# A change to a kernel

A Trainium2 kernel in raw Bass. Each change is traced through the code before it is run; then its result is given, and at the end why.

## The inputs

From the reference program:

~~~python
D_MODEL = 1024
BATCH = 1
SEQ = 256
DEPTH = 4
GRID_W = 64
CTX_LEN = 256
N_MIXERS = 3
EPS = 1e-6
NEG_INF = -1e30
ROPE_BASE = 10000.0
ADA_STD = 0.02
A_HEADS = 16
A_KV_HEADS = 4
A_HEAD_DIM = 64
A_WINDOW = 128
A_BLOCK = 128
A_WIDTH = A_HEADS * A_HEAD_DIM
A_KV_WIDTH = A_KV_HEADS * A_HEAD_DIM
A_IN = 2 * A_WIDTH + 2 * A_KV_WIDTH
B_HEADS = 8
B_NOPE = 128
B_ROPE = 64
B_VDIM = 128
B_Q_RANK = 256
B_KV_RANK = 128
B_BLOCK = 128
B_WIDTH = B_HEADS * B_VDIM
B_IN = B_Q_RANK + B_KV_RANK + B_ROPE + B_WIDTH
C_HEADS = 4
C_QK_DIM = 128
C_V_DIM = 256
C_QK_WIDTH = C_HEADS * C_QK_DIM
C_WIDTH = C_HEADS * C_V_DIM
C_CONV = 5
C_CHUNK = 128
C_IN = 2 * C_QK_WIDTH + 3 * C_WIDTH + 4 * C_HEADS
F_BIAS = 3.0
DEPTH_2 = 1
ATTN_HEADS = 8
ATTN_HD = 64
ATTN_WIDTH = ATTN_HEADS * ATTN_HD
DILATED_PATTERNS = ((128, 1), (512, 4), (2048, 16))
ATTN_BLOCK = 128
DN_HEADS = 4
DN_KD = 128
DN_VD = 128
DN_QK_WIDTH = DN_HEADS * DN_KD
DN_V_WIDTH = DN_HEADS * DN_VD
CONV_K = 4
DN_CHUNK = 64
def setup_inputs(seed=0):
    out = dict(first_inputs(seed))
    for name, value in second_inputs(seed + 1).items():
        if name != "x":
            out[name + "_2"] = value
    return out
def setup_inputs(seed=0):
    import zlib
    import numpy as np
    out = dict(_drawn_inputs(seed))
    spreads = {}
    factors = {'l0_sink': 8.0,
     'l1_g_qa': 3.266,
     'l3_sink': 8.0,
     'norm1_w_2': 4.444,
     'dt_bias_2': 4.01,
     'dn_norm_w_2': 7.798,
     'b_router_2': 64.0,
     'b1_2': 64.0,
     'b2_2': 64.0,
     'norm2_w_2': 8.0}
    for name, (base, spread) in spreads.items():
        noise = np.random.default_rng([zlib.crc32(name.encode()), seed]).standard_normal(out[name].shape)
        drawn = base * np.exp(spread * noise) if base else spread * noise
        out[name] = jnp.asarray(drawn.astype(out[name].dtype))
    for name, factor in factors.items():
        out[name] = (out[name] * factor).astype(out[name].dtype)
    return out
~~~

## The kernel

This version passes the check below. Parts that the changes do not touch are left out, as marked.

~~~python
from contextlib import ExitStack
import concourse.bass as bass
from concourse import mybir
F32 = mybir.dt.float32
I32 = mybir.dt.int32
U32 = mybir.dt.uint32
ALU = mybir.AluOpType
ACT = mybir.ActivationFunctionType
AX = mybir.AxisListType.X
P = 128
D = 1024
KT = D // P
LAT = 256
CTX = 256
TOK = LAT + CTX
TT = TOK // P
CH = 512
# ... lines 18 to 22 left out
        self.sem, self.base = sem, 0
# ... lines 24 to 29 left out
        self.sem, self.n = sem, 0
# ... lines 31 to 36 left out
class WeightStream:
# ... lines 38 to 40 left out
    def add(self, name, w, cuts=None):
        self.first[name] = len(self.chunks)
        rows, cols = w.shape
# ... lines 44 to 50 left out
    def view(self, n):
        src, kt = self.chunks[n]
        cols = src.shape[2]
# ... lines 54 to 63 left out
def constant_tables():
# ... lines 65 to 67 left out
    tabs = {}
# ... lines 69 to 90 left out
    for b in (1, 2, 4, 8, 16, 32, 64):
        low = ((r // b) % 2 == 1) & (c // b == r // b - 1)
        tabs[f"low{b}T"] = low.T
# ... lines 94 to 100 stand in the diff
    at, n = {}, 0
    for k, v in tabs.items():
        at[k] = (n, n + v.shape[1])
        n += v.shape[1]
    return np.concatenate([np.asarray(v, np.float32) for v in tabs.values()], 1), at
VECTOR_ROWS = [
# ... lines 107 to 116 left out
def layers_and_experts_kernel(nc, t, consts_at, out):
    ctx = ExitStack()
    with ctx:
# ... lines 120 to 123 left out
        XT = sb("XT", [P, KT, TOK])
        HT = sb("HT", [P, KT, TOK])
        RING_N = SLOTS * KT * CH
        ARENA_N = 22656
        BIG = sb("BIG", [P, RING_N + ARENA_N])
        PW = sb("PW", [P, 4096])
# ... lines 130 to 136 left out
        GAIN = sb("GAIN", [P, KT, 2])
# ... lines 138 to 140 left out
        SM = sb("SM", [P, 720])
# ... lines 142 to 146 left out
            def take(self, *shape):
                n = 1
                for s in shape:
                    n *= s
                v = BIG[:, RING_N + self.at:RING_N + self.at + n]
                self.at += n
                assert self.at <= ARENA_N, self.at
                names = "abcd"[:len(shape)]
                return v.rearrange(f"p ({' '.join(names)}) -> p {' '.join(names)}",
                                   **dict(zip(names, shape))) if len(shape) > 1 else v
        YT = BIG[:, RING_N:RING_N + KT * TOK].rearrange("p (k t) -> p k t", k=KT)
        SQ = BIG[:, RING_N + KT * TOK:RING_N + 2 * KT * TOK].rearrange("p (k t) -> p k t", k=KT)
        PS = ctx.enter_context(nc.psum_tensor("PS", [P, 8, 512], F32))
# ... lines 160 to 162 left out
        ident, ones = const("ident"), const("ones")
# ... lines 164 to 166 left out
        for r, rows in enumerate(VECTOR_ROWS):
# ... lines 168 to 212 left out
        S = {n: sem(n) for n in names}
# ... lines 214 to 238 left out
            def copy(self, act, b):
                act.wait_ge(chunk_used.sem, self.ring + b + 1)
                nc.scalar.copy(self.rows, self.sums(b)).then_inc(S["rows_copied"].sem, 1)
# ... lines 242 to 248 left out
            def take(self, dve, b):
                dve.wait_ge(*at("columns_ready", b + 1))
                turned = self.sums(b)[:, 0:12].rearrange("p (q h s) -> p q h s", q=2, h=2)
                for q in range(2):
                    pick = slice(2 * b + q, KT + 2 * b + q + 1, KT)
                    ins = nc.vector.tensor_tensor(modulation(0)[:, pick, :], turned[:, q, :, 0:2],
                                                  col("l0_b_ada")[:, pick].unsqueeze(2).to_broadcast([P, 2, 2]), ALU.add)
                    if q == 0:
                        dve_chain.add(ins)
                ins.then_inc(S["columns_taken"].sem, 1)
# ... lines 259 to 277 left out
            def rows_of(self, j, half):
                return self.places[j][half].rearrange("p k n -> p (k n)").rearrange("p (m d) -> p m d", d=D)
# ... lines 280 to 364 left out
        def norm_rows(dve, tok, rows=range(KT)):
# ... lines 366 to 646 left out
                        nc.vector.tensor_tensor(YT[:, m, CONTEXT], YT[:, m, LATENT], XT[:, m, LATENT], ALU.mult).then_inc(S["d_ready"].sem, 1)
# ... lines 648 to 667 left out
        def attention(units, scale, score, value, mask_of, sink, gate, together=True, parts=1):
# ... lines 669 to 745 left out
                    def copies(i):
                        n = len(units[i][2]) * P
                        if i >= 2:
                            act.wait_ge(*at("heads_ready", i - 1))
                        for h in range(2):
                            act.wait_ge(*at("probs_turned", 2 * i + h + 1))
                            nc.scalar.copy(turned[:, i % 2, h, 0:n], PS[:, 4 + h, 0:n]).then_inc(S["turned_copied"].sem, 1)
# ... lines 753 to 1212 left out
        def memory_layer():
            H, DV = 4, 256
# ... lines 1215 to 1230 left out
            def take(*shape):
                n = 1
                for x in shape:
                    n *= x
                v = SM[:, small[0]:small[0] + n]
                small[0] += n
                names = "abcd"[:len(shape)]
                return v if len(shape) == 1 else v.rearrange(f"p ({' '.join(names)}) -> p {' '.join(names)}",
                                                             **dict(zip(names, shape)))
# ... lines 1240 to 1344 left out
                            S["d_ready"].sem, 1)
# ... lines 1346 to 1446 left out
                    tt(u, ig, cum, ALU.subtract).then_inc(S["d_ready"].sem, 1)
# ... lines 1448 to 1517 left out
            with nc.Block() as block:
# ... lines 1519 to 1548 left out
                                S["d_ready"].sem, 1)
# ... lines 1550 to 1642 left out
                def _(dve):
# ... lines 1644 to 1697 left out
                    nc.vector.scalar_tensor_tensor(gate_of(0, H - 1), gated(0, H - 1), 1.0, gated(0, H - 1), ALU.mult, ALU.mult,
                                                   accum_out=ss[:, H - 1:H]).then_inc(S["squares_ready"].sem, 1)
# ... lines 1700 to 1764 left out
        w_router = BIG[:, 12 * 2048:12 * 2048 + KT * 32].rearrange("p (k e) -> p k e", k=KT)
        token_rms, token_rstd = SM[:, 700:702], SM[:, 702:704]
# ... lines 1767 to 1773 stand in the diff
            H = 4
# ... lines 1775 to 1783 left out
            def take(*shape):
                n = 1
                for x in shape:
                    n *= x
                v = SM[:, small[0]:small[0] + n]
                small[0] += n
                names = "abcd"[:len(shape)]
                return v if len(shape) == 1 else v.rearrange(f"p ({' '.join(names)}) -> p {' '.join(names)}",
                                                             **dict(zip(names, shape)))
# ... lines 1793 to 1913 left out
                            nc.scalar.activation(g, ex, ACT.Ln, bias=1.0).then_inc(S["d_ready"].sem, 1)
                            nc.scalar.activation(t2[:, 0, :], bcast("A_log_2"), ACT.Exp).then_inc(S["d_ready"].sem, 1)
                            nc.scalar.activation(beta, ba[:, :, 0:4], ACT.Sigmoid).then_inc(S["d_ready"].sem, 1)
# ... lines 1917 to 2052 left out
                            S["d_ready"].sem, 1)
# ... lines 2054 to 2096 left out
            with nc.Block() as block:
# ... lines 2098 to 2187 left out
                                ins.then_inc(S["d_ready"].sem, 1)
# ... lines 2189 to 2237 left out
                    def copies(i):
                        if i >= 2:
                            act.wait_ge(*at("heads_ready", i - 1))
                        act.wait_ge(*at("probs_turned", i + 1))
                        nc.scalar.copy(turned[:, i % 2, :, 0:width(i)], PS[:, 1, :].rearrange("p (h k) -> p h k", h=2)[:, :, 0:width(i)]).then_inc(
                            S["turned_copied"].sem, 1)
# ... lines 2244 to 2293 left out
                def _(dve):
# ... lines 2295 to 2350 left out
                    dve_chain.link(dve, nc.vector.scalar_tensor_tensor(y[:, 7, :], o_[:, 7, :], 1.0, o_[:, 7, :], ALU.mult, ALU.mult,
                                                                       accum_out=rs[:, 7:8]))
# ... lines 2353 to 2375 left out
                         ("probs_turned", N), ("turned_copied", N), ("heads_ready", N), ("heads_taken", N)):
                S[n].passed(k)
# ... lines 2378 to 2383 stand in the diff
            rest = [12 * 2048 + KT * E]
            def take(buf, at, *shape):
                n = 1
                for x in shape:
                    n *= x
                v = buf[:, at[0]:at[0] + n]
                at[0] += n
                names = "abcd"[:len(shape)]
                return v if len(shape) == 1 else v.rearrange(f"p ({' '.join(names)}) -> p {' '.join(names)}",
                                                             **dict(zip(names, shape)))
            htok = take(BIG, rest, 2, D)
            bias1 = take(BIG, rest, 256)
            bias2 = take(BIG, rest, D)
            scores_by = take(BIG, rest, LAT)
            onehot, placed = take(BIG, rest, 2, K, E), take(BIG, rest, 2, K, E)
# ... lines 2399 to 2429 stand in the diff
            i8 = take(SM, sm, 2, 8).bitcast(U32)
            spare = [0]
            heavy, light, heavy_rank, light_rank, key, own = (take(PW, spare, E) for _ in range(6))
            key_of, blocks_of, some_of = (take(PW, spare, 1) for _ in range(3))
            later = take(PW, spare, 2, E)
            ranks = take(PW, spare, 3, E)
            count = ranks[:, 0, :]
# ... lines 2437 to 2445 stand in the diff
            square_sums, sums, rms, rstd = take(SM, sm, 4), take(SM, sm, 2), take(SM, sm, 2), take(SM, sm, 2)
            ending = {n: ctx.enter_context(nc.semaphore(n)) for n in (
# ... lines 2448 to 2453 stand in the diff
                    return eng.value_load(plan[3:4, 0:1], min_val=LAT * K // SLOT, max_val=MAX_BLOCKS)
                @block.sync
                def _(sp):
# ... lines 2457 to 2484 left out
                    for n in range(2):
                        for g in range(2):
                            half = slice(g * 512, g * 512 + 512)
# ... lines 2488 to 2491 left out
                def _(act):
# ... lines 2493 to 2497 left out
                    nc.scalar.copy(scores_by, PS[:, 0, 0:LAT]).then_inc(S["e_ready"].sem, 1)
                    act.wait_ge(*at("square_sum_ready", 1))
                    nc.scalar.activation(token_rms, PS[:, 7, 0:2], ACT.Sqrt, bias=const("eps"), scale=1.0 / D).then_inc(S["rms_ready"].sem, 1)
# ... lines 2501 to 2523 stand in the diff
                    copy_gains(0)
                    nc.scalar.activation(square_sums[:, 1:2], ones[:, 0:1], ACT.Sigmoid)
# ... lines 2526 to 2548 stand in the diff
                        nc.scalar.activation(rms[:, n:n + 1], sums[:, n:n + 1], ACT.Sqrt, bias=const("eps"), scale=1.0 / D).then_inc(
                            ending["last_rms_ready"], 1)
                    nc.scalar.activation(rms[:, 0:1], ones[:, 0:1], ACT.Sqrt)
                    act.wait_ge(ending["tile_scattered"], 1)
                    square_half(0)
                    act.wait_ge(ending["half_weighed"], 1)
                    square_half(1)
                    act.wait_ge(ending["tile_scattered"], 2)
                    square_half(2)
                    root_of_tile(0)
                    act.wait_ge(ending["half_weighed"], 3)
                    square_half(3)
                    root_of_tile(1)
                    for n in range(2):
                        act.wait_ge(ending["half_weighed"], 2 * n + 2)
                        act.wait_ge(ending["rstd_known"], n + 1)
# ... lines 2565 to 2567 left out
                def _(pe):
                    def router_products(rows):
                        for k in rows:
                            g = 32 * (k % 4)
                            ins = nc.tensor.matmul(PS[g:g + E, 0, 0:LAT], w_gained[:, k, :], XT[:, k, LATENT], start=(k < 4), stop=(k >= 4),
                                                   skip_group_check=True)
# ... lines 2574 to 2615 left out
                    pe.wait_ge(*at("d_ready", 3))
                    turn_gains(1)
                    pe.wait_ge(*at("a_ready", 2))
                    nc.tensor.matmul(PS[:, 6, 0:E], ones, sel[:, 0, :], start=True, stop=False)
                    nc.tensor.matmul(PS[:, 6, 0:E], ones, sel[:, 1, :], start=False, stop=True)
# ... lines 2621 to 2641 stand in the diff
                        if not piecewise:
                            pe.wait_ge(loop["xt_copied"], i * KT + KT)
                        for c in range(8):
                            if piecewise:
# ... lines 2646 to 2655 stand in the diff
                            if beside is not None:
                                beside(c)
                    def gather_next(i):
                        pe.wait_ge(loop["pick_ready"], i + 3)
                        gather()
                    def scatter_last(i):
# ... lines 2662 to 2664 left out
                        scatter(1).then_inc(loop["scattered"], 1)
                    def spread_places(r):
                        for k in range(K):
                            row = E + r * K + k
                            ins = nc.tensor.matmul(PS[:, 4 + k // 2, k % 2 * LAT:k % 2 * LAT + LAT], ident[0:E + 2 * K, row:row + 1].to_broadcast([E + 2 * K, P]),
# ... lines 2670 to 2703 stand in the diff
                            pe.wait_ge(loop["gains_copied"], 1)
                            nc.tensor.matmul(PS[:, 7, 2 * P:2 * P + 2 * E], ones[0:E, :], flat(later[0:E, :, :]), start=True, stop=True).then_inc(
                                loop["order_ready"], 1)
                        if c == 1:
                            pe.wait_ge(loop["plan_ready"], 1)
                            nc.tensor.transpose(PS[0:5, 7, 0:P], plan_by, ident).then_inc(loop["plan_turned"], 1)
# ... lines 2710 to 2719 left out
                    pe.wait_ge(loop["gates_copied"], 1)
                    pe.wait_ge(loop["gate_clipped"], 1)
                    pe.wait_ge(steps, 5)
                    spread_places(0)
# ... lines 2724 to 2748 stand in the diff
                    for a in range(2):
                        scatter(a).then_inc(ending["tile_scattered"], 1)
                @block.vector
                def _(dve):
                    norm_gain(dve, 4, "norm2_w_2", 1, part=1)
                    def link(ins):
# ... lines 2755 to 2761 stand in the diff
                    def add_square(k):
# ... lines 2763 to 2802 left out
                    tt(gates, v8[:, :, 0:K], v8[:, :, 0:1].to_broadcast([P, 2, K]), ALU.subtract).then_inc(S["a_ready"].sem, 1)
                    link(ts(slot, const("slot_col"), 0.0, None, ALU.add))
                    dve.wait_ge(*at("b_ready", 1))
                    link(nc.vector.tensor_copy(flat(ranks), PS[:, 6, 0:3 * E]))
# ... lines 2807 to 2812 stand in the diff
                                                    dest[:, n, :].unsqueeze(2).to_broadcast([P, K, SLOT]), ALU.is_equal).then_inc(steps, 1)
                        dve.wait_ge(steps, done(2))
                        nc.vector.tensor_scalar(dest, dest, -float(SLOT), None, ALU.add).then_inc(steps, 1)
                        nc.vector.tensor_reduce(pick[:, 0, :], eq[:, 0, :, :].rearrange("p k s -> p s k"), AX, ALU.add).then_inc(steps, 1)
                        nc.vector.tensor_reduce(pick[:, 1, :], eq[:, 1, :, :].rearrange("p k s -> p s k"), AX, ALU.add).then_inc(
                            loop["pick_ready"], 1)
                    link(ts(blocks, count, 0.0, None, ALU.is_gt))
                    link(nc.vector.memset(blocks[:, 0:2], 1.0))
# ... lines 2821 to 2826 stand in the diff
                    link(tt(light, some, heavy, ALU.subtract))
# ... lines 2828 to 2852 left out
                    nc.vector.tensor_copy(plan[0:5, :], PS[0:5, 7, 0:P]).then_inc(loop["plan_copied"], 1)
# ... lines 2854 to 2863 left out
                    nc.vector.tensor_tensor(gates_known, gates, gsum.unsqueeze(2).to_broadcast([P, 2, K]), ALU.mult).then_inc(loop["gates_ready"], 1)
                    dve.wait_ge(loop["gates_ready"], 1)
                    for n in range(2):
                        link(nc.vector.tensor_tensor(placed[:, n, :, :], onehot[:, n, :, :],
# ... lines 2868 to 2874 stand in the diff
                        nc.vector.tensor_scalar(gate_, PS[:, 4, :], 7.0, None, ALU.min).then_inc(loop["gate_clipped"], 1)
                        dve.wait_ge(used, i * 12 + 8)
                        nc.vector.tensor_scalar(up, PS[:, 5, :], 7.0, -7.0, ALU.min, ALU.max).then_inc(steps, 1)
# ... lines 2878 to 2898 stand in the diff
                    for r, dst in enumerate((drow, grow)):
                        for h in range(2):
                            dve.wait_ge(loop["places_ready"], 2 * r + h + 1)
# ... lines 2902 to 2930 stand in the diff
                                                ALU.add).then_inc(ending["tile_summed"], 1)
                    def invert(n):
                        dve.wait_ge(ending["last_rms_ready"], n + 1)
                        nc.vector.reciprocal(rstd[:, n:n + 1], rms[:, n:n + 1]).then_inc(ending["rstd_known"], 1)
                    def scale_half(n):
                        dve.wait_ge(ending["rstd_known"], n + 1)
                        nc.vector.tensor_scalar(out_rows[:, n, 0:512], out_rows[:, n, 0:512], rstd[:, n:n + 1], None, ALU.mult).then_inc(
                            ending["half_normed"], 1)
                    dve.wait_ge(ending["tile_scattered"], 1)
                    weigh(1)
                    dve.wait_ge(ending["half_summed"], 1)
                    weigh(0)
                    dve.wait_ge(ending["tile_scattered"], 2)
                    weigh(3)
                    add_halves(0)
                    dve.wait_ge(ending["half_summed"], 3)
                    weigh(2)
                    invert(0)
                    dve.wait_ge(ending["half_weighed"], 2)
# ... lines 2950 to 2965 left out
def kernel(**inputs):
# ... lines 2967 to 2972 left out
    def give(name, a):
        arrays[f"in_{name}"] = a
        aps[name] = nc.dram_tensor(f"in_{name}", a.shape, _mybir.dt.from_np(a.dtype), kind="ExternalInput").ap()
    inputs = {name: _np.ascontiguousarray(a) for name, a in inputs.items()}
    packed = {name for r in VECTOR_ROWS for name, _ in r} | {name for name, _ in BROADCAST}
    rows = [_np.concatenate([inputs[name].reshape(k, P) for name, k in r]) for r in VECTOR_ROWS]
    rows = _np.stack([_np.concatenate([r, _np.zeros((P - len(r), P), r.dtype)]) for r in rows])
    give("vector_columns", _np.ascontiguousarray(rows.transpose(2, 0, 1)))
# ... lines 2981 to 2988 stand in the diff
        if name.endswith("_2") and a.ndim > 1:
            a = a.reshape(a.shape[1:])
        if name in ADA:
            first = FIRST_COLUMNS[ADA.index(name)]
            columns = a[:, first * CH:].T.reshape(-1, CH // P, P, D)
# ... lines 2994 to 3008 left out
~~~

## The check

Each version is built for the chip and then run in the instruction-level simulator with its race detector on. The run must end, and the outputs must be finite and agree with the reference within bounds. A version can fail by a data race, a semaphore race, a deadlock, NaN or inf, wrong values, a read of memory that it has not written, or a refusal by the build. The simulator fills memory that was never written with NaN and refuses most reads of bytes that still belong to an earlier tile.

## Change 1, to the kernel above

~~~diff
--- before.py
+++ after.py
@@ -94,7 +94,7 @@
         if b == 1:
             tabs["low1"] = low
     tabs["slot_row"] = np.broadcast_to(np.arange(64), (P, 64))
-    tabs["slot_col"] = (p % 64)[:, None]
+    tabs["slot_col"] = (p % 32)[:, None] + np.array([0, 32])
     tabs["expert_row"] = np.broadcast_to(np.arange(32), (P, 32))
     tabs["quarters"] = p[:, None] % 32 == np.arange(32)
     tabs["partition"] = p[:, None]
@@ -1767,7 +1767,7 @@
         hybrid_squares = PW[:, 2 * TOK:2 * TOK + KT * LAT].rearrange("p (k t) -> p k t", k=KT)
         def lay_residual(n):
             for j in range(4):
-                ins = nc.tensor.matmul(PS[:, n, j * P:(j + 1) * P], XT[:, n % 2 * 4 + j, n // 2 * P:(n // 2 + 1) * P], ident,
+                ins = nc.tensor.matmul(PS[:, n, j * P:(j + 1) * P], XT[:, 2 * n + j % 2, j // 2 * P:(j // 2 + 1) * P], ident,
                                        start=(j == 0), stop=False, is_transpose=True, skip_group_check=True)
             return ins
         def hybrid_mixer():
@@ -2378,6 +2378,7 @@
         hybrid_mixer()
         def routed_experts():
             E, K, SLOT, F = 32, 4, 64, 1024
+            PART = 32
             MAX_BLOCKS = LAT * K // SLOT + E
             W = expert_weights
             bias_landed = ctx.enter_context(nc.semaphore("expert_bias_landed"))
@@ -2399,31 +2400,31 @@
             by_token = take(BIG, rest, 2, E + 2 * K)
             gates_of, dest0, gates_known = by_token[:, :, 0:E], by_token[:, :, E:E + K], by_token[:, :, E + K:E + 2 * K]
             gates_by = take(BIG, rest, LAT)
-            gain_split = take(BIG, rest, 512)
+            gain_split = take(BIG, rest, 256)
             gain_rows = take(BIG, rest, D)
-            xg = take(BIG, rest, 512)
+            xturned = take(BIG, rest, 2, KT, PART)
             norm_rows = take(BIG, rest, D)
             pw = [0]
             gate_, up, sig, act_ = (take(PW, pw, 512) for _ in range(4))
-            xt, at_, ys = take(PW, pw, 4, 2, SLOT), take(PW, pw, 4, 2, SLOT), take(PW, pw, 512)
+            xt, at_, ys = take(PW, pw, 2, KT, PART), take(PW, pw, 2, KT, PART), take(PW, pw, 512)
             eq = take(PW, pw, 2, K, SLOT)
             hbuf, hat = HT[:].rearrange("p k t -> p (k t)"), [0]
             drow, grow, eq2 = (take(hbuf, hat, K, LAT) for _ in range(3))
-            pick, spread = take(hbuf, hat, 2, SLOT), take(hbuf, hat, LAT)
+            pick, spread = take(hbuf, hat, 2, SLOT), take(hbuf, hat, 2, LAT)
             w_gained, w_shifted = (PW[:, n * KT * E:(n + 1) * KT * E].rearrange("p (k e) -> p k e", k=KT) for n in range(2))
             shift_sums, shift_scores = PW[:, 2 * KT * E:2 * KT * E + E], PW[:, 2 * KT * E + E:2 * KT * E + 2 * E]
             gained, shift = GAIN[:, :, 0:1], modulation(4)[:, 3 * KT:4 * KT, :]
             def product(m):
                 return PS[:, m, 0:LAT] if m < 6 else PS[:, m - 2, LAT:2 * LAT]
             def load_bias1(sp, e):
-                sp.dma_start(bias1[0:P:8, :], t["b1_rows"][e, :, :].rearrange("o r c -> (o r) c")).then_inc(bias_landed, 16)
+                sp.dma_start(bias1[0:P:16, :], t["b1_rows"][e, :, :].rearrange("o r c -> (o r) c")).then_inc(bias_landed, 16)
             def flat(x):
                 return x.rearrange("p a b -> p (a b)")
             sm = [0]
             lg, sel = take(SM, sm, 2, E), take(SM, sm, 2, E)
             v8, gates, idx = take(SM, sm, 2, 8), take(SM, sm, 2, K), take(SM, sm, 2, K)
             gsum, blocks, pend, pos = take(SM, sm, 2), take(SM, sm, E), take(SM, sm, E), take(SM, sm, 2, E)
-            dest, slot, tmp = take(SM, sm, 2, K), take(SM, sm, 1), take(SM, sm, E)
+            dest, slot, tmp = take(SM, sm, 2, K), take(SM, sm, 2), take(SM, sm, E)
             some, rank, scratch = take(SM, sm, E), take(SM, sm, E), take(SM, sm, E)
             plan_by = take(SM, sm, 5)
             plan = take(SM, sm, P).bitcast(I32)
@@ -2437,9 +2438,9 @@
             used = ctx.enter_context(nc.semaphore("expert_chunk_used"))
             steps = ctx.enter_context(nc.semaphore("block_steps"))
             loop = {n: ctx.enter_context(nc.semaphore(n)) for n in (
-                "pick_ready spread_ready gathered gathered_copied gate_summed gate_clipped sigmoid_ready act_ready act_turned "
-                "act_copied y_copied scattered bias_used ranked order_ready plan_ready plan_turned plan_copied gate_exp_ready gates_ready gates_spread "
-                "last_rows_ready gains_copied first_blocks_ready places_ready places_copied gates_turned gates_copied bias2_scaled gather_turned xt_copied "
+                "pick_ready spread_ready gathered gate_summed gate_clipped sigmoid_ready act_ready act_turned "
+                "y_copied scattered bias_used ranked order_ready plan_ready plan_turned plan_copied gate_exp_ready gates_ready gates_spread "
+                "last_rows_ready gains_copied first_blocks_ready places_ready places_copied gates_turned gates_copied bias2_scaled bias2_added gather_turned xt_copied "
                 "router_scaled shift_summed squares_gathered".split())}
             first_blocks = take(SM, sm, 1).bitcast(I32)
             out_rows, squares = htok, take(PW, [0], 4, 512)
@@ -2448,6 +2449,8 @@
                 "tile_scattered half_summed half_weighed tile_summed last_rms_ready rstd_known half_normed other_half_normed half_stored".split())}
             first = ws.first["w_out_2"]
             done, n_plain = tile_signals([None, None, None, first, None, None, None, first + 1])
+            def sums_of(half):
+                return PS[:, half % 2 * 2:half % 2 * 2 + 2, half // 2 * 256:half // 2 * 256 + 256]
             with nc.Block() as block:
                 def trips(eng):
                     eng.wait_ge(loop["plan_copied"], 1)
@@ -2501,23 +2504,22 @@
                     act.wait_ge(*at("inverse_ready", 1))
                     for n, bank in enumerate((1, 2, 3, 0)):
                         act.wait_ge(*at("transposed", n + 1))
-                        nc.scalar.activation(htok[:, bank // 2, bank % 2 * 512:bank % 2 * 512 + 512], PS[:, bank, :], ACT.Copy,
-                                             scale=token_rstd[:, bank // 2:bank // 2 + 1]).then_inc(S["d_ready"].sem, 1)
+                        for a in range(2):
+                            ins = nc.scalar.activation(htok[:, a, bank * 256:bank * 256 + 256], PS[:, bank, a * 256:a * 256 + 256], ACT.Copy,
+                                                       scale=token_rstd[:, a:a + 1])
+                        ins.then_inc(S["d_ready"].sem, 1)
                     def copy_gains(g):
                         act.wait_ge(*at("transposed", 6 - g))
-                        nc.scalar.copy(gain_split[64 * g:64 * g + 64, :], PS[64 * g:64 * g + 64, 7, :])
+                        for q in (2 * g, 2 * g + 1):
+                            rows = slice(PART * q, PART * q + PART)
+                            nc.scalar.copy(gain_split[rows, :], PS[rows, 7, q % 2 * 256:q % 2 * 256 + 256])
                         nc.scalar.copy(gain_rows[:, g * 512:g * 512 + 512], PS[:, 7, :]).then_inc(loop["gains_copied"], 1)
-                    def copy_gathered(i):
-                        act.wait_ge(loop["gathered"], i + 1)
-                        nc.scalar.copy(xg, PS[:, 6, :]).then_inc(loop["gathered_copied"], 1)
                     def copy_turned(i):
                         act.wait_ge(loop["gather_turned"], i + 1)
-                        turned = PS[:, 6, :].rearrange("p (j g s) -> p j g s", j=4, g=2)
                         for k in range(KT):
-                            nc.scalar.activation(xt[:, k % 4, k // 4, :], turned[:, k % 4, k // 4, :], ACT.Identity, bias=shift[:, k, :],
+                            nc.scalar.activation(xt[:, :, k, :], xturned[:, :, k, :], ACT.Identity, bias=shift[:, k, :],
                                                  scale=gained[:, k, :]).then_inc(loop["xt_copied"], 1)
                     copy_gains(1)
-                    copy_gathered(0)
                     copy_turned(0)
                     act.wait_ge(*at("a_ready", 3))
                     nc.scalar.activation(gates, gates, ACT.Exp).then_inc(loop["gate_exp_ready"], 1)
@@ -2526,23 +2528,16 @@
                     def sigmoid(i):
                         act.wait_ge(loop["gate_clipped"], i + 1)
                         nc.scalar.activation(sig, gate_, ACT.Sigmoid, scale=1.702).then_inc(loop["sigmoid_ready"], 1)
-                    def copies(i):
-                        act.wait_ge(loop["act_turned"], i + 1)
-                        nc.scalar.copy(at_, PS[:, 7, :].rearrange("p (j g s) -> p j g s", j=4, g=2)).then_inc(loop["act_copied"], 1)
                     act.wait_ge(loop["gates_turned"], 1)
                     nc.scalar.copy(gates_by[0:E + 2 * K, :], PS[0:E + 2 * K, 7, 0:LAT]).then_inc(loop["gates_copied"], 1)
                     n = trips(act)
                     sigmoid(0)
-                    copy_gathered(1)
-                    copies(0)
                     copy_turned(1)
                     with act.Fori(1, n) as i:
                         sigmoid(i)
-                        copies(i)
-                        copy_gathered(i + 1)
                         copy_turned(i + 1)
                     def square_half(bank):
-                        nc.scalar.activation(squares[:, bank, :], PS[:, bank, :], ACT.Square, accum_out=square_sums[:, bank:bank + 1]).then_inc(
+                        nc.scalar.activation(squares[:, bank, :].rearrange("p (b x) -> p b x", b=2), sums_of(bank), ACT.Square, accum_out=square_sums[:, bank:bank + 1]).then_inc(
                             ending["half_summed"], 1)
                     def root_of_tile(n):
                         act.wait_ge(ending["tile_summed"], n + 1)
@@ -2621,21 +2616,25 @@
                     nc.tensor.matmul(PS[:, 6, E:2 * E], const("before"), sel[:, 0, :], start=True, stop=True)
                     nc.tensor.matmul(PS[:, 6, 2 * E:3 * E], const("before"), sel[:, 1, :], start=True, stop=False)
                     nc.tensor.matmul(PS[:, 6, 2 * E:3 * E], ones, sel[:, 0, :], start=False, stop=True).then_inc(S["b_ready"].sem, 1)
+                    def rows_of(g):
+                        return slice(PART * g, PART * g + PART)
+                    def part_of(bank, g, u):
+                        return PS[rows_of(g), bank, u * 256:u * 256 + 256]
                     def gather():
                         for a in range(2):
-                            for g in range(2):
-                                ins = nc.tensor.matmul(PS[64 * g:64 * g + 64, 6, :], pick[:, a, :], htok[:, a, g * 512:g * 512 + 512],
-                                                       start=(a == 0), stop=(a == 1))
+                            for u in range(2):
+                                for g in range(4):
+                                    features = htok[:, a, :].rearrange("p (k q r) -> p k q r", q=4, r=PART)[:, :, g, :]
+                                    ins = nc.tensor.matmul(part_of(6, g, u).rearrange("p (k r) -> p k r", r=PART),
+                                                           pick[:, a, u * PART:u * PART + PART], features, start=(a == 0 and u == 0),
+                                                           stop=(a == 1), tile_position=(0, PART * g), skip_group_check=True)
                         ins.then_inc(loop["gathered"], 1)
-                    def turn_gathered(i):
-                        pe.wait_ge(loop["gathered_copied"], i + 1)
-                        for j in range(4):
-                            ins = nc.tensor.transpose(PS[:, 6, j * P:(j + 1) * P], xg[:, j * P:(j + 1) * P], ident)
-                        ins.then_inc(loop["gather_turned"], 1)
                     def scatter(a):
-                        for g in range(2):
-                            ins = nc.tensor.matmul(PS[:, 2 * a + g, :], spread[64 * g:64 * g + 64, a * P:(a + 1) * P],
-                                                   ys[64 * g:64 * g + 64, :], start=False, stop=False, skip_group_check=True)
+                        for u in range(2):
+                            for g in range(4):
+                                ins = nc.tensor.matmul(PS[:, g, a * 256:a * 256 + 256], spread[rows_of(g), u, a * P:(a + 1) * P],
+                                                       ys[rows_of(g), u * 256:u * 256 + 256], start=False, stop=False, tile_position=(PART * g, 0),
+                                                       skip_group_check=True)
                         return ins
                     def first_products(i, load, beside=None, piecewise=False):
                         pe.wait_ge(loop["bias_used"], i + 1)
@@ -2646,10 +2645,12 @@
                                 pe.wait_ge(loop["xt_copied"], c + 1)
                             pe.wait_ge(chunk_landed[c], load * 16 + 16)
                             for half in range(2):
-                                for g in range(2):
-                                    ins = nc.tensor.matmul(PS[64 * g:64 * g + 64, 4 + half, :], xt[:, c % 4, c // 4, :],
-                                                           W[:, c, half * F + g * 512:half * F + g * 512 + 512], start=False, stop=(c == 7),
-                                                           skip_group_check=True)
+                                columns = W[:, c, half * F:half * F + F].rearrange("p (k q x) -> p k q x", q=4, x=64)
+                                for u in range(2):
+                                    for g in range(4):
+                                        ins = nc.tensor.matmul(part_of(4 + half, g, u).rearrange("p (k x) -> p k x", x=64), xt[:, u, c, :],
+                                                               columns[:, :, g, :], start=False, stop=(c == 7), tile_position=(0, PART * g),
+                                                               skip_group_check=True)
                                 if c == 7 and half == 0:
                                     ins.then_inc(loop["gate_summed"], 1)
                             ins.then_inc(used, 1)
@@ -2670,34 +2671,24 @@
                                                    gates_by[0:E + 2 * K, :], start=(k % 2 == 0), stop=True, skip_group_check=True)
                             if k % 2 == 1:
                                 ins.then_inc(loop["places_ready"], 1)
-                    def second_products(i, load, beside=None, gather_here=True):
-                        pe.wait_ge(loop["act_ready"], i + 1)
-                        for j in range(4):
-                            cols = slice(j // 2 * 2 * P + j % 2, (j // 2 + 1) * 2 * P, 2)
-                            ins = nc.tensor.transpose(PS[:, 7, j * P:(j + 1) * P], act_[:, cols], ident)
-                        ins.then_inc(loop["act_turned"], 1)
-                        if gather_here:
-                            gather_next(i)
-                        else:
-                            turn_gathered(i + 1)
-                        pe.wait_ge(loop["act_copied"], i + 1)
+                    def second_products(i, load, beside=None):
+                        pe.wait_ge(loop["act_turned"], i + 1)
                         for k in range(KT):
-                            if gather_here and k == 2:
-                                turn_gathered(i + 1)
                             if beside is not None and k == KT // 2:
                                 beside()
                             if k % 2 == 0:
                                 pe.wait_ge(chunk_landed[8 + k // 2], load * 16 + 16)
-                            for g in range(2):
-                                ins = nc.tensor.matmul(PS[64 * g:64 * g + 64, 7, :], at_[:, k % 4, k // 4, :],
-                                                       W[:, 8 + k // 2, k % 2 * D + g * 512:k % 2 * D + g * 512 + 512], start=(k == 0),
-                                                       stop=(k == KT - 1))
+                            for u in range(2):
+                                for g in range(4):
+                                    ins = nc.tensor.matmul(part_of(7, g, u), at_[:, u, k, :],
+                                                           W[:, 8 + k // 2, k % 2 * D + g * 256:k % 2 * D + g * 256 + 256],
+                                                           start=(k == 0 and u == 0), stop=(k == KT - 1), tile_position=(0, PART * g),
+                                                           skip_group_check=True)
                             if k % 2 == 1:
                                 ins.then_inc(used, 1)
                     pe.wait_ge(loop["pick_ready"], 2)
                     pe.wait_ge(*at("d_ready", 4))
                     gather()
-                    turn_gathered(0)
                     def sort_and_plan(c):
                         if c == 0:
                             pe.wait_ge(loop["ranked"], 1)
@@ -2724,25 +2715,30 @@
                     def spread_gates():
                         pe.wait_ge(loop["places_copied"], 2)
                         spread_places(1)
-                    second_products(0, 0, beside=spread_gates, gather_here=False)
+                    second_products(0, 0, beside=spread_gates)
                     load = pe.value_load(plan[0:1, 1:2], min_val=0, max_val=E - 1)
                     first_products(1, load)
                     scatter_last(1)
+                    gather_next(1)
                     second_products(1, load)
                     load = pe.value_load(plan[0:1, 2:3], min_val=0, max_val=E - 1)
                     first_products(2, load)
                     pe.wait_ge(loop["bias2_scaled"], 1)
                     for a in range(2):
-                        for g in range(2):
-                            nc.tensor.matmul(PS[:, 2 * a + g, :], gates_by[0:E, a * P:(a + 1) * P], bias2[0:E, g * 512:g * 512 + 512],
-                                             start=False, stop=False, skip_group_check=True)
+                        for g in range(4):
+                            ins = nc.tensor.matmul(PS[:, g, a * 256:a * 256 + 256], gates_by[0:E, a * P:(a + 1) * P], bias2[0:E, g * 256:g * 256 + 256],
+                                                   start=False, stop=False, skip_group_check=True)
+                    ins.then_inc(loop["bias2_added"], 1)
+                    pe.wait_ge(loop["bias2_added"], 1)
                     scatter_last(2)
+                    gather_next(2)
                     second_products(2, load)
                     n = trips(pe)
                     with pe.Fori(3, n) as i:
                         load = pe.value_load(plan[0:1, bass.ds(i, 1)], min_val=0, max_val=E - 1)
                         first_products(i, load)
                         scatter_last(i)
+                        gather_next(i)
                         second_products(i, load)
                     pe.wait_ge(loop["spread_ready"], n)
                     pe.wait_ge(loop["y_copied"], n)
@@ -2755,7 +2751,7 @@
                         dve_chain.link(dve, ins)
                     def lay_bias(pieces=range(4)):
                         for piece in pieces:
-                            ins = nc.vector.stream_shuffle(PS[:, 4 + piece // 2, piece % 2 * 256:piece % 2 * 256 + 256], bias1, [8 * piece] * 32)
+                            ins = nc.vector.stream_shuffle(PS[:, 4 + piece // 2, piece % 2 * 256:piece % 2 * 256 + 256], bias1, [16 * (piece // 2)] * 32)
                         if 3 in pieces:
                             ins.then_inc(loop["bias_used"], 1)
                     tt, ts = nc.vector.tensor_tensor, nc.vector.tensor_scalar
@@ -2807,6 +2803,9 @@
                     for n in range(2):
                         ts(pick[:, n, :], const("slot_row"), ranks[:, 1 + n, 0:1], sel[:, n, 0:1], ALU.is_equal, ALU.mult).then_inc(
                             loop["pick_ready"], 1)
+                    def turn_gathered(i):
+                        dve.wait_ge(loop["gathered"], i + 1)
+                        nc.vector.transpose(xturned, PS[:, 6, :].rearrange("p (u k r) -> p u k r", u=2, r=PART)).then_inc(loop["gather_turned"], 1)
                     def tables(done):
                         for n in range(2):
                             nc.vector.tensor_tensor(eq[:, n, :, :], const("slot_row").unsqueeze(1).to_broadcast([P, K, SLOT]),
@@ -2821,6 +2820,7 @@
                     for r in range(1, LAT // SLOT):
                         link(nc.vector.scalar_tensor_tensor(blocks, count, float(SLOT * r), blocks, ALU.is_gt, ALU.add))
                     ts(first_blocks, blocks[:, 0:1], -1.0, None, ALU.add).then_inc(loop["first_blocks_ready"], 1)
+                    turn_gathered(0)
                     stt = nc.vector.scalar_tensor_tensor
                     link(ts(some, blocks, 1.0, None, ALU.min))
                     link(ts(heavy, blocks, 1.5, None, ALU.is_gt))
@@ -2868,7 +2868,6 @@
                                                      gates_known[:, n, :].unsqueeze(2).to_broadcast([P, K, E]), ALU.mult))
                         nc.vector.tensor_reduce(gates_of[:, n, :], placed[:, n, :, :].rearrange("p k e -> p e k"), AX,
                                                 ALU.add).then_inc(loop["gates_spread"], 1)
-                    dve.wait_ge(loop["gathered"], 1)
                     tables(lambda x: x)
                     def activation(i):
                         dve.wait_ge(loop["gate_summed"], i + 1)
@@ -2878,21 +2877,26 @@
                         dve.wait_ge(loop["gate_clipped"], i + 1)
                         dve.wait_ge(loop["sigmoid_ready"], i + 1)
                         nc.vector.tensor_tensor(sig, gate_, sig, ALU.mult).then_inc(steps, 1)
-                        dve.wait_ge(steps, i * 8 + 6)
+                        dve.wait_ge(steps, i * 10 + 6)
                         nc.vector.scalar_tensor_tensor(act_, up, 1.0, sig, ALU.add, ALU.mult).then_inc(loop["act_ready"], 1)
+                        dve.wait_ge(loop["act_ready"], i + 1)
+                        nc.vector.transpose(at_.rearrange("p u (k j) s -> p (u k) j s", j=2), act_.rearrange("p (k r j) -> p k j r", r=PART, j=2)).then_inc(loop["act_turned"], 1)
                     def load_of(i):
                         return dve.value_load(plan[0:1, bass.ds(i, 1)], min_val=0, max_val=E - 1)
-                    def gates_of_slots(i, load=None):
-                        nc.vector.scalar_tensor_tensor(eq2, drow, slot, grow, ALU.is_equal, ALU.mult).then_inc(steps, 1)
-                        dve.wait_ge(steps, i * 8 + 7)
-                        if load is not None:
-                            dve.wait_ge(bias_landed, load * 16 + 16)
+                    def gates_of_slots(u):
+                        nc.vector.scalar_tensor_tensor(eq2, drow, slot[:, u:u + 1], grow, ALU.is_equal, ALU.mult).then_inc(steps, 1)
+                    def spread_slots(i):
+                        dve.wait_ge(steps, i * 10 + 7)
+                        nc.vector.tensor_reduce(spread[:, 0, :], eq2.rearrange("p k t -> p t k"), AX, ALU.add).then_inc(steps, 1)
+                        dve.wait_ge(steps, i * 10 + 8)
+                        gates_of_slots(1)
+                        dve.wait_ge(steps, i * 10 + 9)
+                        nc.vector.tensor_reduce(spread[:, 1, :], eq2.rearrange("p k t -> p t k"), AX, ALU.add).then_inc(loop["spread_ready"], 1)
                         nc.vector.tensor_scalar(slot, slot, float(SLOT), None, ALU.add).then_inc(steps, 1)
-                    def spread_slots():
-                        nc.vector.tensor_reduce(spread, eq2.rearrange("p k t -> p t k"), AX, ALU.add).then_inc(loop["spread_ready"], 1)
                     def outputs(i):
                         dve.wait_ge(used, i * 12 + 12)
-                        nc.vector.tensor_tensor(ys, PS[:, 7, :], gain_split, ALU.mult).then_inc(loop["y_copied"], 1)
+                        nc.vector.tensor_tensor(ys.rearrange("p (u n) -> p u n", u=2), PS[:, 7, :].rearrange("p (u n) -> p u n", u=2),
+                                                gain_split.unsqueeze(1).to_broadcast([P, 2, 256]), ALU.mult).then_inc(loop["y_copied"], 1)
                     activation(0)
                     dve.wait_ge(loop["plan_copied"], 1)
                     load = load_of(1)
@@ -2902,29 +2906,32 @@
                             if r + h == 2:
                                 dve.wait_ge(bias_landed, load * 16 + 16)
                             nc.vector.tensor_copy(flat(dst[:, 2 * h:2 * h + 2, :]), PS[:, 4 + h, :]).then_inc(loop["places_copied"], 1)
+                    turn_gathered(1)
                     dve.wait_ge(loop["places_copied"], 4)
+                    gates_of_slots(0)
                     lay_bias()
-                    gates_of_slots(0)
-                    spread_slots()
+                    spread_slots(0)
                     dve.wait_ge(loop["gains_copied"], 2)
                     outputs(0)
-                    dve.wait_ge(loop["gathered"], 2)
-                    tables(lambda x: 8 + x)
+                    tables(lambda x: 10 + x)
                     dve.wait_ge(*at("late_loaded", 32))
                     nc.vector.tensor_tensor(bias2[0:E, :], bias2[0:E, :], gain_rows[0:E, :], ALU.mult).then_inc(loop["bias2_scaled"], 1)
                     n = trips(dve)
                     with dve.Fori(1, n) as i:
                         activation(i)
-                        gates_of_slots(i, load_of(i + 1))
+                        load = load_of(i + 1)
+                        turn_gathered(i + 1)
+                        dve.wait_ge(bias_landed, load * 16 + 16)
+                        gates_of_slots(0)
                         lay_bias()
                         dve.wait_ge(loop["scattered"], i)
-                        spread_slots()
-                        dve.wait_ge(loop["gathered"], i + 2)
-                        tables(lambda x: i * 8 + (8 + x))
+                        spread_slots(i)
+                        tables(lambda x: i * 10 + (10 + x))
                         outputs(i)
                     def weigh(bank):
-                        nc.vector.tensor_tensor(out_rows[:, bank // 2, bank % 2 * 512:bank % 2 * 512 + 512], PS[:, bank, :],
-                                                norm_rows[:, bank % 2 * 512:bank % 2 * 512 + 512], ALU.mult).then_inc(ending["half_weighed"], 1)
+                        half = slice(bank % 2 * 512, bank % 2 * 512 + 512)
+                        nc.vector.tensor_tensor(out_rows[:, bank // 2, half].rearrange("p (b x) -> p b x", b=2), sums_of(bank),
+                                                norm_rows[:, half].rearrange("p (b x) -> p b x", b=2), ALU.mult).then_inc(ending["half_weighed"], 1)
                     def add_halves(n):
                         dve.wait_ge(ending["half_summed"], 2 * n + 2)
                         nc.vector.tensor_tensor(sums[:, n:n + 1], square_sums[:, 2 * n:2 * n + 1], square_sums[:, 2 * n + 1:2 * n + 2],
@@ -2981,8 +2988,8 @@
     tokens = _np.concatenate([inputs["x"][0], inputs["ctx"][0]])
     give("token_columns", _np.ascontiguousarray(tokens.T.reshape(KT, P, TOK).transpose(1, 0, 2)))
     give("broadcast_row", _np.concatenate([inputs[name].reshape(-1) for name, _ in BROADCAST]))
-    gate_up = inputs["b1_2"].reshape(32, 2, 2, 512).transpose(0, 2, 1, 3).reshape(32, 2, 1024)
-    give("b1_rows", _np.repeat(gate_up, 2, axis=1).reshape(32, 16, 256))
+    gate_up = inputs["b1_2"].reshape(32, 2, 4, 4, 64).transpose(0, 3, 1, 2, 4)
+    give("b1_rows", _np.ascontiguousarray(gate_up.reshape(32, 8, 256)))
     for name, a in inputs.items():
         if name in packed or name in ("b1_2", "x", "ctx"):
             continue
~~~

### Trace

1. The diff, in order.
 - `slot_col` becomes two columns.
 - `lay_residual` puts features 2n, 2n+1 of both token tiles into bank n.
 - `PART`, `gain_split`, `xturned`, `xt`, `at_`, `spread`, `slot` and the `bias1` rows are reshaped.
 - `gathered_copied` and `act_copied` go; `bias2_added` and `sums_of` arrive.
 - ACT: `htok` copies, `copy_gains`, `copy_turned` and `square_half` change; two copy functions go.
 - PE: `gather`, `scatter`, `first_products` and `second_products` use 32-wide tiles; PE transposes of the gathered rows go.
 - DVE: `turn_gathered`, the transpose into `at_`, ten `steps` per block, `lay_bias`, `weigh`.
 - Host: the `b1_rows` order.

2. Space. PW holds 4*512 + 3*512 + 512 = 4096 floats, exactly its size. HT holds 3072 + 128 + 512 = 3712 of 4096. The BIG takes shrink by 256. SM grows by one float, and the printed takes reach about 590, below `token_rms` at 700. Nothing overflows.

3. Do the new layouts agree? Bank 6 holds, at partition 32g+s and column u*256+k*32+r, feature k*128+32g+r of slot 32u+s. The 32×32 transpose puts it at partition 32g+r of `xturned[:, u, k, s]`, which is feature p of chunk k. `act_` column u*256+kq*64+2r+j on rows of g is feature kq*256+64g+2r+j; the transpose gives `at_[32g+r, u, 2kq+j, s]`, feature kq*256+2p+j. The old strided slices gave the same assignment for W chunk 8+k//2.

4. Bias: `b1_rows` row 2q+half lands on partition 16*(2q+half) = 32q+16half, and the mask `[16 * (piece // 2)]` picks 16*half in each quadrant. Both u pieces receive the same 256 columns, ordered (k, x). This agrees with `columns[:, :, g, :]`.

5. Accumulation bits. `gather` has `start=(a == 0 and u == 0)`: each quadrant is cleared once, u=1 then overwrites where the bits are clear, and a=1 adds. `second_products` does the same at k=0. The Trainium skill's PSUM page makes the zero region the bank times the written quadrants, so the four g groups are independent.

6. Does `steps` count? `tables` gives 2+1+1 = 4. `activation(0)` adds up (5) and sig (6), the wait is 6; `gates_of_slots(0)` 7; reduce 8; `gates_of_slots(1)` 9; slot 10. The next `tables` waits for 12. For i=1: 10+4=14, then 16 against `i * 10 + 6`. PE's `steps` wait of 5 still means the bank 5 read is done. The counts hold.

7. Does `xturned` or bank 6 get overwritten early? `turn_gathered(i+1)` follows `activation(i)`, which waits `gate_summed` i+1, and PE reached that only after `xt_copied` i*8+8, so ACT has finished reading. `gather_next(i+1)` waits `pick_ready` i+4, signalled by the `tables` issued after `turn_gathered(i+1)` on DVE. `tables` rewrites `pick` only after that turn waited for `gathered`. These hold for trips 0, 1 and n−1. The call `gather_next(0)` lies in lines left out.

8. Is there a cycle? In trip i, DVE's `turn_gathered(i+1)` needs `gather_next(i)`, which needs `scatter_last(i)` and `pick_ready` i+3; both depend on products of DVE trip i−1. `second_products(i)` needs `act_turned` i+1, signalled before that turn. No cycle appears in the printed lines.

9. Row tiles: `scatter` uses rows 32g only for bank g, so different row tiles write different banks. The `bias2` matmuls, on row tile 0, write all four banks, and `pe.wait_ge(loop["bias2_added"], 1)` separates them from `scatter_last(2)`. Full-row products stand between them and the earlier scatter, and `first_products(2)` waits there for `xt_copied` 24, which follows the gather issued after that scatter.

10. The ending. Old `scatter(0)` wrote banks 0 and 1, and `scatter(1)` banks 2 and 3. Now each writes `PS[:, g, a * 256:a * 256 + 256]` for g = 0..3: both touch banks 0 to 3. The PE code is unchanged and has no wait between:
 `for a in range(2): scatter(a).then_inc(ending["tile_scattered"], 1)`.
 Does a reader start after the first increment? ACT: `act.wait_ge(ending["tile_scattered"], 1)`, then `square_half(0)`, which reads `sums_of(0)` = banks 0, 1, columns 0:256. DVE: the same wait for 1, then `weigh(1)`, banks 2, 3, columns 0:256. Meanwhile PE streams the eight matmuls of `scatter(1)` into columns 256:512 of those same banks, all four quadrants. The columns are disjoint but the bank and quadrant are the same. The PSUM page states that a TensorE write with a ScalarE or VectorE access to one bank × quadrant collides, even at disjoint columns. No line orders them.

11. Do the two readers stay apart? ACT runs half 0, waits `half_weighed` 1, runs half 1 on banks 2, 3, waits `tile_scattered` 2, then runs half 2 on banks 0, 1. DVE runs `weigh(0)` on banks 0, 1 after `half_summed` 1, then `weigh(3)` on banks 2, 3 after only `tile_scattered` 2. ACT's half 2 does not wait for `half_weighed` 2, nor does `weigh(3)` wait for `half_summed` 2. Formerly these were four different banks; now `square_half(2)` can meet `weigh(0)`, and `square_half(1)` can meet `weigh(3)`. Two reads on one bank × quadrant collide as well, by the same page.

12. Weighing. Layout, counters, space and loop order close. The ending keeps a schedule built for one bank per half-tile while `scatter` and `sums_of` now spread each tile over all four banks. The overlap of `scatter(1)` with the readers released by `tile_scattered` 1 is met first and follows directly from the release; the read pairs come after. The forecast is a PSUM bank conflict with nothing ordering the accesses. The remaining doubt is whether the detector objects to disjoint columns.

Verdict before the run: it fails with a data race (chance of passing: 14 in 100).

### Result

The version failed with a data race.

~~~text
PsumBankConflict: PSUM bank conflict (core 0): DVE READ(PS) and the earlier PE WRITE(PS) both use PSUM bank 2, partitions 0-31, and nothing orders them: the earlier instruction is PE instruction #11398 and engine DVE is only synchronized with PE instructions through #11391.
Prior Instruction I-12279 :  PE Matmult out=[dt.float32@PS_set+1280:[[4096, 128], [1, 256]]] in=[dt.float32@PW_set+265472:[[4096, 32], [1, 256]], dt.float32@HT_set+265728:[[4096, 32], [1, 128]]] start_tensor_calc=False stop_tensor_calc=False tile_size=(32, 128) tile_position=(64, 0) 
Current Instruction I-12620 : DVE TensorTensor wait:S[tile_scattered]>=1 out=[dt.float32@BIG_set+25344:[[34944, 128], [1, 512]]] in=[dt.float32@PS_set+1024:[[4096, 128], [512, 2], [1, 256]], dt.float32@BIG_set+31568:[[34944, 128], [1, 512]]] op=AluOpType.mult  update:S[half_weighed]++1
~~~

## Trying a fix

Step 10 found it: DVE's wait for `tile_scattered` 1 releases `weigh(1)` (I-12620), reading bank 2, columns 0:256, while `scatter(1)` (I-12279) writes bank 2 at +1280, columns 256:512; PE #11398 is past #11391. Step 11's read pairs, likewise unordered, are mended with it.

~~~diff
--- before.py
+++ after.py
@@ -2545,9 +2545,9 @@
                             ending["last_rms_ready"], 1)
                     nc.scalar.activation(rms[:, 0:1], ones[:, 0:1], ACT.Sqrt)
-                    act.wait_ge(ending["tile_scattered"], 1)
+                    act.wait_ge(ending["tile_scattered"], 2)
                     square_half(0)
                     act.wait_ge(ending["half_weighed"], 1)
                     square_half(1)
-                    act.wait_ge(ending["tile_scattered"], 2)
+                    act.wait_ge(ending["half_weighed"], 2)
                     square_half(2)
                     root_of_tile(0)
@@ -2944,9 +2944,9 @@
                         nc.vector.tensor_scalar(out_rows[:, n, 0:512], out_rows[:, n, 0:512], rstd[:, n:n + 1], None, ALU.mult).then_inc(
                             ending["half_normed"], 1)
-                    dve.wait_ge(ending["tile_scattered"], 1)
+                    dve.wait_ge(ending["tile_scattered"], 2)
                     weigh(1)
                     dve.wait_ge(ending["half_summed"], 1)
                     weigh(0)
-                    dve.wait_ge(ending["tile_scattered"], 2)
+                    dve.wait_ge(ending["half_summed"], 2)
                     weigh(3)
                     add_halves(0)
~~~

Both readers now start after both scatters. Halves 0 and 2 alternate between ACT and DVE on banks 0 and 1, halves 1 and 3 on banks 2 and 3, each handed over by a count. `half_weighed` rises in the order 1, 0, 3, 2 and `half_summed` in the order 0 to 3, so the waits form no cycle. The open risk is wrong values or a fault in the left-out output lines; a pass is likely. Chance of passing: 86 in 100.

The patched version passed the check.

The run confirms that with both readers held to `tile_scattered` 2 and the two new counts the check reports no fault; the patched version was not run on a chip. The patch cures the fault. It gives up the overlap of `scatter(1)` with the first readers, which the shared banks rule out. No run tested the `half_weighed` 2 and `half_summed` 2 waits alone. The printed lines show no other fault; the output lines of the ending are left out, and only the passing run speaks for them.

## Why change 1 failed

The deciding rule is the one on the Trainium skill's PSUM page: two engines must not access one bank × quadrant at once, disjoint columns and two reads included. Before the change the same waits were sound, because `scatter(0)` wrote banks 0 and 1 and `scatter(1)` banks 2 and 3. By that page a chip would raise `PSUM_COLLISION` when the two overlap, and the read would mostly return wrong data; not run on a chip.

The trace in hindsight. Step 10 decided it, and it holds. The result settles step 12's doubt: the checker objects although the columns are disjoint. The read pairs of step 11, which also holds, were not reported in the failing run. The patched version orders them, because it waits for `half_weighed` 2 and `half_summed` 2 there. Step 7 leaves `gather_next(0)` to lines left out.

To carry over. When a change moves tiles from separate PSUM banks into column halves of shared banks, recheck every wait that released a reader after one tile, and every pair of readers on different engines, by bank × quadrant rather than by column.
